# A change to a kernel

A Trainium2 kernel in Tile. Each change is traced through the code before it is run; then its result is given, and at the end why.

## The inputs

From the reference program:

~~~python
D_MODEL = 1024
BATCH = 1
SEQ = 512
DEPTH = 2
CONV_CH = 512
N_HEADS = 8
HEAD_DIM = 64
ATTN_CH = N_HEADS * HEAD_DIM
D_MIX = CONV_CH + ATTN_CH
D_IN = 2 * CONV_CH + 3 * ATTN_CH
CONV_K = 31
GRID_W = 64
WIN_R = 8
WIN_C = 16
Q_CB = 16
N_CB = GRID_W // Q_CB
BAND_C = Q_CB + WIN_C
D_FF = 2816
N_EXPERTS = 8
TOP_K = 2
D_FF_EXPERT = 3584
MOE_BLK = 128
N_DENSE = (DEPTH + 1) // 2
N_MOE = DEPTH // 2
D_PLE = 256
LN_EPS = 1e-5
DEEPNORM_ALPHA = (2.0 * DEPTH) ** 0.25
DEEPNORM_BETA = (8.0 * DEPTH) ** -0.25
kernel_name = "hybrid_conformer_natten_moe_deepnorm_encoder"
_drawn_inputs = setup_inputs
def setup_inputs(seed: int = 0) -> dict:
    key = jax.random.key(seed)
    ks = jax.random.split(key, 32)
    f32 = jnp.float32
    nrm = lambda k, shape, s: jax.random.normal(k, shape, f32) * s
    gain = lambda k, shape: 1.0 + 0.02 * jax.random.normal(k, shape, f32)
    return {
        "x": jax.random.normal(ks[0], (BATCH, SEQ, D_MODEL), f32),
        "p": jax.random.normal(ks[1], (DEPTH, BATCH, SEQ, D_PLE), f32),
        "ln_in_g": gain(ks[2], (D_MODEL,)),
        "ln_in_b": nrm(ks[3], (D_MODEL,), 0.02),
        "w_in": nrm(ks[4], (DEPTH, D_MODEL, D_IN), D_MODEL ** -0.5),
        "b_in": nrm(ks[5], (DEPTH, D_IN), 0.02),
        "conv_w": nrm(ks[6], (DEPTH, CONV_K, CONV_CH), CONV_K ** -0.5),
        "conv_b": nrm(ks[7], (DEPTH, CONV_CH), 0.02),
        "conv_ln_g": gain(ks[8], (DEPTH, CONV_CH)),
        "conv_ln_b": nrm(ks[9], (DEPTH, CONV_CH), 0.02),
        "rpb": nrm(ks[10], (DEPTH, N_HEADS, 2 * WIN_R - 1, 2 * WIN_C - 1), 0.02),
        "w_out": nrm(ks[11], (DEPTH, D_MIX, D_MODEL), D_MIX ** -0.5 * DEEPNORM_BETA),
        "b_out": nrm(ks[12], (DEPTH, D_MODEL), 0.02),
        "ln1_g": gain(ks[13], (DEPTH, D_MODEL)),
        "ln1_b": nrm(ks[14], (DEPTH, D_MODEL), 0.02),
        "ffn_w1": nrm(ks[15], (N_DENSE, D_MODEL, D_FF), D_MODEL ** -0.5),
        "ffn_w3": nrm(ks[16], (N_DENSE, D_MODEL, D_FF), D_MODEL ** -0.5),
        "ffn_w2": nrm(ks[17], (N_DENSE, D_FF, D_MODEL), D_FF ** -0.5 * DEEPNORM_BETA),
        "w_router": nrm(ks[18], (N_MOE, D_MODEL, N_EXPERTS), D_MODEL ** -0.5),
        "moe_w1": nrm(ks[19], (N_MOE, N_EXPERTS, D_MODEL, D_FF_EXPERT), D_MODEL ** -0.5),
        "moe_w3": nrm(ks[20], (N_MOE, N_EXPERTS, D_MODEL, D_FF_EXPERT), D_MODEL ** -0.5),
        "moe_w2": nrm(ks[21], (N_MOE, N_EXPERTS, D_FF_EXPERT, D_MODEL), D_FF_EXPERT ** -0.5 * DEEPNORM_BETA),
        "ple_w": nrm(ks[22], (DEPTH, D_PLE, D_MODEL), D_PLE ** -0.5 * DEEPNORM_BETA),
        "ple_gate_w": nrm(ks[23], (DEPTH, D_MODEL, D_MODEL), D_MODEL ** -0.5),
        "ple_gate_b": nrm(ks[24], (DEPTH, D_MODEL), 0.02),
        "ln2_g": gain(ks[25], (DEPTH, D_MODEL)),
        "ln2_b": nrm(ks[26], (DEPTH, D_MODEL), 0.02),
    }
def setup_inputs(seed=0):
    import zlib
    import numpy as np
    out = dict(_drawn_inputs(seed))
    spreads = {}
    factors = {'b_in': 6.306,
     'conv_b': 4.451,
     'conv_ln_g': 4.884,
     'conv_ln_b': 6.48,
     'rpb': 52.245,
     'ple_gate_b': 24.908,
     'b_out': 3.021}
    for name, (base, spread) in spreads.items():
        noise = np.random.default_rng([zlib.crc32(name.encode()), seed]).standard_normal(out[name].shape)
        drawn = base * np.exp(spread * noise) if base else spread * noise
        out[name] = __import__('jax').numpy.asarray(drawn.astype(out[name].dtype))
    for name, factor in factors.items():
        out[name] = (out[name] * factor).astype(out[name].dtype)
    return out
~~~

## The kernel

This version passes the check below. Parts that the changes do not touch are left out, as marked.

~~~python
from contextlib import ExitStack
import numpy as np
import concourse.bass as bass
import concourse.tile as tile
from concourse import mybir
from concourse._compat import with_exitstack
from concourse.masks import make_identity
F32 = mybir.dt.float32
F32R = mybir.dt.float32r
F16 = mybir.dt.float16
I32 = mybir.dt.int32
U32 = mybir.dt.uint32
AF = mybir.ActivationFunctionType
OP = mybir.AluOpType
# ... lines 15 to 17 left out
P = 128
T = 512
TB = T // P
D = 1024
KD = D // P
DEPTH = 2
CH = 512
CB = CH // P
NH = 8
KW = 31
# ... lines 28 to 31 left out
NCB = GW // QC
# ... lines 33 to 36 left out
NE = 8
FE = 3584
EPS = 1e-5
ALPHA = (2.0 * DEPTH) ** 0.25
NEG = -1.0e30
C_BIN, C_CW, C_CB, C_CG, C_CLB, C_L1G, C_L1B, C_L2G, C_L2B, C_N = 0, 20, 144, 148, 152, 156, 164, 172, 180, 188
# ... lines 43 to 45 left out
def encoder_kernel(ctx: ExitStack, tc: tile.TileContext, A: dict, out: bass.AP, dbg=None):
# ... lines 47 to 49 left out
    const = ctx.enter_context(tc.tile_pool(name="const", bufs=1))
    small = ctx.enter_context(tc.tile_pool(name="small", bufs=4))
    res = ctx.enter_context(tc.tile_pool(name="res", bufs=1))
# ... lines 53 to 55 left out
    def mm_tile(shape=None):
        return psum.tile(shape or [P, 512], F32, tag="mm", name="mm", bufs=6)
    def tp_tile(shape=None):
        return psum.tile(shape or [P, 4, P], F32, tag="tp", name="tp", bufs=2)
    R = [res.tile([P, D], F32, name=f"R{t}") for t in range(TB)]
    for tb in range(TB):
        nc.sync.dma_start(R[tb], A["x"][0, tb * P:(tb + 1) * P, :])
    cols = const.tile([P, DEPTH * C_N + 16], F32, name="cols")
# ... lines 64 to 70 left out
    def col(i, base, k=0):
        c = i * C_N + base + k
        return cols[:, c:c + 1]
    def bcast_row(dst, row):
        n = row.shape[-1]
        nc.sync.dma_start(dst, bass.AP(tensor=row.tensor, offset=row.offset, ap=[[0, P], [1, n]]))
    def split(hi, lo, src, eng=None):
        nc.scalar.activation(hi, src, AF.Copy)
        (eng or nc.vector).tensor_tensor(lo, src, hi.bitcast(F32), op=OP.subtract)
    def mm3(o, lh, ll, rh, rl, start, stop):
        nc.tensor.matmul(o, lhsT=lh, rhs=rh, start=start, stop=False)
        nc.tensor.matmul(o, lhsT=lh, rhs=rl, start=False, stop=False)
        nc.tensor.matmul(o, lhsT=ll, rhs=rh, start=False, stop=stop)
    dense = ExitStack()
    whl = dense.enter_context(tc.tile_pool(name="whl", bufs=3))
    tpool = dense.enter_context(tc.tile_pool(name="tpool", bufs=4))
    def unit():
        return tpool.tile([P, 2, 4, T], F32R, tag="T", name="T")
    def kslice(w, r0, nk, c0, n):
        return w[r0:r0 + nk * P, c0:c0 + n].rearrange("(k p) c -> p k c", p=P)
    class Stream:
        def __init__(self):
            self.specs, self.ready = [], []
        def add(self, a, b, *pieces):
            self.specs.append((a, b, pieces))
        def issue(self, eng=None):
            if not self.specs:
                return
            a, b, pieces = self.specs.pop(0)
            raw = wraw.tile([P, 2048], F32, tag="raw", name="raw")[:, :a * b].rearrange("p (a b) -> p a b", b=b)
            n = b // len(pieces)
            for q, src in enumerate(pieces):
                nc.sync.dma_start(raw[:, :, q * n:(q + 1) * n], src)
            hi = whl.tile([P, 2048], F32R, tag="hi", name="hi")[:, :a * b].rearrange("p (a b) -> p a b", b=b)
            lo = whl.tile([P, 2048], F32R, tag="lo", name="lo")[:, :a * b].rearrange("p (a b) -> p a b", b=b)
            split(hi, lo, raw, eng)
            self.ready.append((hi, lo))
        def next(self):
            return self.ready.pop(0)
    st = Stream()
    FG = ((0, 8), (8, 8), (16, 6))
    for i in range(DEPTH):
        w = A["w_in"][i]
        for h in range(2):
            st.add(4, 512, kslice(w, h * 512, 4, 2048, 512))
        for c in range(4):
            st.add(KD, 256, kslice(w, 0, KD, c * P, P), kslice(w, 0, KD, CH + c * P, P))
            st.add(KD, 256, kslice(w, 0, KD, 1024 + c * P, P), kslice(w, 0, KD, 1536 + c * P, P))
        for ch in range(2):
            for r0 in (512, 0):
                st.add(4, 512, kslice(A["w_out"][i], r0, 4, ch * 512, 512))
        for ch in range(2):
            for h in range(2):
                st.add(4, 512, kslice(A["ple_gate_w"][i], h * 512, 4, ch * 512, 512))
        if i % 2 == 0:
            for f0, nf in FG:
                for f in range(f0, f0 + nf):
                    st.add(KD, 256, kslice(A["ffn_w1"][0], 0, KD, f * P, P), kslice(A["ffn_w3"][0], 0, KD, f * P, P))
                for ch in range(2):
# ... lines 130 to 140 stand in the diff
                nc.vector.bn_stats(s6[:, h], x[:, h * 512:(h + 1) * 512])
            mv = small.tile([P, 2], F32, name="mv")
            nc.vector.bn_aggr(mv, s6)
            ve = small.tile([P, 1], F32, name="ve")
            nc.vector.tensor_scalar(ve, mv[:, 1:2], EPS, None, op0=OP.add)
            rs = small.tile([P, 1], F32, name="rs")
# ... lines 147 to 190 stand in the diff
        for k in range(nk):
            mm3(ps, uh[:, k0 + k, ts], ul[:, k0 + k, ts], w[0][:, k], w[1][:, k], start and k == 0, stop and k == nk - 1)
# ... lines 193 to 199 stand in the diff
            for tb in range(TB):
                if h == 0 and tb == TB - 1 and middle is not None:
                    middle()
                tok_block(pss[tb], tb, hT[h], 0, 4, w, h == 0, h == 1)
# ... lines 204 to 210 stand in the diff
            ap = es.enter_context(tc.tile_pool(name=f"attn{i}", bufs=1))
            vd = dram.tile([T, CH], F32, name=f"vd{i}")
            vb = ap.tile([P, CH], F32, name="vb", tag="u", bufs=3)
            bcast_row(vb, A["b_in"][i, 2048:2560])
            for tb in range(TB):
                vt = ap.tile([P, CH], F32, name="vt", tag="w2k", bufs=4)
                nc.vector.tensor_tensor(vt, vps[tb], vb, op=OP.add)
                nc.sync.dma_start(vd[tb * P:(tb + 1) * P, :], vt)
# ... lines 219 to 224 stand in the diff
            ma_h, ma_l = mixa[:, 0], mixa[:, 1]
            def load_v(hp):
                v = ap.tile([P, NCB, 2, P], F32, name="v", bufs=2)
                for j in range(NCB):
                    for ih in range(2):
                        src = vd[:, :].rearrange("(r c) n -> r c n", c=GW)[ih * 4:ih * 4 + 4, BAND0[j]:BAND0[j] + BAND, hp * P:(hp + 1) * P]
                        nc.sync.dma_start(v[:, j, ih], src)
                vb_hp[hp] = v
            class Tile:
                pass
            def load_bias(t):
                t.E = ap.tile([P, 2, 256], F32, name="E", bufs=2)
                nc.sync.dma_start(t.E, A["bias"][i, t.hp, t.j])
# ... lines 238 to 252 stand in the diff
                for s in range(2):
                    nc.scalar.activation(t.S[:, s], t.S[:, s], AF.Exp, bias=nm[:, s:s + 1], accum_out=sm[:, s:s + 1])
                t.sm = sm
            def stage_b(t):
                pt = tp_tile()
                for s in range(2):
                    for ih in range(2):
                        nc.tensor.transpose(pt[:, 2 * s + ih], t.S[:, s, ih * P:(ih + 1) * P], ident)
                t.pT = ap.tile([P, 4, P], F32, name="pT", bufs=2)
                nc.scalar.activation(t.pT, pt, AF.Copy)
                t.rc = small.tile([P, 2], F32, name="rc")
                nc.vector.reciprocal(t.rc, t.sm)
            def stage_c(t):
                po = mm_tile([P, 2, 64])
                for s in range(2):
                    for ih in range(2):
                        nc.tensor.matmul(po[:, s], lhsT=t.pT[:, 2 * s + ih], rhs=vb_hp[t.hp][:, t.j, ih, s * 64:(s + 1) * 64],
                                         start=ih == 0, stop=ih == 1)
                t.o = ap.tile([P, 2, 64], F32, name="o", bufs=2)
                nc.vector.tensor_tensor(t.o, po, t.rc[:, :, None].to_broadcast([P, 2, 64]), op=OP.mult)
            def stage_d(t):
                pt = tp_tile([P, P])
                nc.tensor.transpose(pt, t.o.rearrange("p a b -> p (a b)"), ident)
                pv = pt.rearrange("p (r c) -> p r c", c=QC)
                mh = ma_h[:, t.hp].rearrange("p (r c) -> p r c", c=GW)[:, :, t.j * QC:(t.j + 1) * QC]
                ml = ma_l[:, t.hp].rearrange("p (r c) -> p r c", c=GW)[:, :, t.j * QC:(t.j + 1) * QC]
                nc.scalar.activation(mh, pv, AF.Copy)
                nc.vector.tensor_tensor(ml, pv, mh.bitcast(F32), op=OP.subtract)
            def slot(main=None, light=False):
                for t in list(pipe):
                    t.age += 1
                    if t.age == 2:
                        stage_b(t)
                    elif t.age == 3:
                        stage_c(t)
# ... lines 288 to 294 stand in the diff
                    if taps_p:
                        taps_p.pop(0)()
                if main is not None:
                    main()
                if ready:
                    t = ready.pop(0)
                    stage_a(t)
                    pipe.append(t)
                    t.age = 0
                    if ready:
                        load_bias(ready[0])
            def hblock(w, c0, evac):
                o = mm_tile()
                def half(h):
                    def f():
                        th, tl = hT[h][:, 0], hT[h][:, 1]
                        for q in range(4):
                            k = 4 * h + q
                            mm3(o, w[0][:, k, c0:c0 + P], w[1][:, k, c0:c0 + P], th[:, q], tl[:, q], k == 0, k == KD - 1)
# ... lines 314 to 316 left out
                for h in range(2):
                    slot(half(h), light=c0 == 0)
            def glu(cb):
                w = st.next()
                st.issue(nc.gpsimd)
                at = ap.tile([P, T], F32, name="at", tag="w2k", bufs=4)
                tg = ap.tile([P, T], F32, name="tg", tag="w2k", bufs=4)
                u = ap.tile([P, T + 30], F32, name="u", tag="u", bufs=3)
                nc.gpsimd.memset(u[:, :15], 0.0)
                nc.gpsimd.memset(u[:, T + 15:], 0.0)
                hblock(w, 0, lambda o: nc.scalar.activation(at, o, AF.Identity, scale=0.5, bias=hbias[:, cb:cb + 1]))
                hblock(w, P, lambda o: nc.scalar.activation(tg, o, AF.Tanh, scale=0.5, bias=hbias[:, 4 + cb:5 + cb]))
                nc.vector.scalar_tensor_tensor(out=u[:, 15:T + 15], in0=tg, scalar=1.0, in1=at, op0=OP.add, op1=OP.mult)
                y = acc[cb]
                cw = lambda t: col(i, C_CW, cb * KW + t)
# ... lines 332 to 344 stand in the diff
                w = st.next()
                st.issue(nc.gpsimd if hp < 3 else None)
                load_v(hp)
                q = ap.tile([P, T], F32, name="q", bufs=1)
                k = ap.tile([P, T], F32, name="k", bufs=1)
                hblock(w, 0, lambda o: nc.vector.tensor_scalar(
                    q.rearrange("p (j r c) -> p r j c", r=ROWS, c=QC), o.rearrange("p (r j c) -> p r j c", r=ROWS, c=QC),
                    col(i, C_BIN, 8 + hp), 0.125, op0=OP.add, op1=OP.mult))
                hblock(w, P, lambda o: nc.scalar.activation(k, o, AF.Identity, bias=col(i, C_BIN, 12 + hp)))
                qk[hp] = (q, k)
                for j in range(NCB):
# ... lines 356 to 359 left out
                    ready.append(t)
# ... lines 361 to 363 left out
            wo = [st.next()]
            pso = [[None] * TB, [None] * TB]
            def part(ch, tbs, hps):
                def f():
                    for tb in tbs:
                        if pso[ch][tb] is None:
                            pso[ch][tb] = mm_tile()
                        ts = slice(tb * P, (tb + 1) * P)
                        for hp in hps:
                            mm3(pso[ch][tb], ma_h[:, hp, ts], ma_l[:, hp, ts], wo[ch][0][:, hp], wo[ch][1][:, hp], hp == 0, False)
                return f
            for hp in range(3):
                slot(part(0, (0, 1), (hp,)))
            while ready or pipe:
# ... lines 378 to 383 stand in the diff
            for cb in range(CB):
                nc.tensor.matmul(pm, lhsT=onesm, rhs=acc[cb], start=cb == 0, stop=cb == CB - 1)
            pvr = tp_tile([P, 4])
            sqs = []
            for cb in range(CB):
                nc.vector.tensor_tensor(acc[cb], acc[cb], pm, op=OP.subtract)
                sq = ap.tile([P, T], F32, name="sq", tag="w2k", bufs=4)
                nc.scalar.activation(sq, acc[cb], AF.Square)
                sqs.append(sq)
            part(0, (0, 1), (3,))()
            part(0, (2, 3), (0,))()
            for tb in range(TB):
                for cb in range(CB):
                    nc.tensor.matmul(pvr[:, tb:tb + 1], lhsT=sqs[cb][:, tb * P:(tb + 1) * P], rhs=onesm[:, :1],
                                     start=cb == 0, stop=cb == CB - 1)
            ve = small.tile([P, 4], F32, name="ve4")
            nc.vector.tensor_scalar(ve, pvr, EPS, None, op0=OP.add)
            rs = small.tile([P, 4], F32, name="rs4")
            nc.gpsimd.tensor_tensor(rs, ve, neghalf, op=OP.pow)
            part(0, (2,), (1, 2, 3))()
            pr = tp_tile([P, T])
            for tb in range(TB):
                nc.tensor.matmul(pr[:, tb * P:(tb + 1) * P], lhsT=rs[:, tb:tb + 1].to_broadcast([P, P]), rhs=ident,
                                 start=True, stop=True)
            st.issue()
            wc = st.next()
            part(0, (3,), (1, 2, 3))()
            for cb in range(CB):
                nc.vector.tensor_tensor(acc[cb], acc[cb], pr, op=OP.mult)
                nc.scalar.activation(acc[cb], acc[cb], AF.Silu, scale=col(i, C_CG, cb), bias=col(i, C_CLB, cb))
# ... lines 414 to 418 left out
            for tb in range(TB):
                tok_block(pso[0][tb], tb, mixc, 0, 4, wc, False, True)
                add_res(0, tb, pso[0][tb])
            wc = st.next()
# ... lines 423 to 428 left out
    def add_res(ch, tb, ps):
        x = R[tb][:, ch * 512:(ch + 1) * 512]
        nc.vector.tensor_tensor(x, x, ps, op=OP.add)
    class Ple:
        def __init__(self, work, i, hT):
            self.work, self.i, self.hT = work, i, hT
            pr = work.tile([P, TB, DPLE], F32, name="pr", tag="w4k", bufs=2)
            nc.sync.dma_start(pr, A["p"][i, 0].rearrange("(t p) c -> p t c", p=P))
            self.u = work.tile([P, 2, 4, T], F32R, name="U", tag="U", bufs=1)
            self.pT, self.wp = self.u[:, :, 0:2], self.u[:, :, 2:4]
            for k in range(2):
                pt = tp_tile()
                for tb in range(TB):
                    nc.tensor.transpose(pt[:, tb], pr[:, tb, k * P:(k + 1) * P], ident)
                v = pt.rearrange("p a b -> p (a b)")
                nc.scalar.activation(self.pT[:, 0, k], v, AF.Copy)
                nc.vector.tensor_tensor(self.pT[:, 1, k], v, self.pT[:, 0, k].bitcast(F32), op=OP.subtract)
            self.gb = work.tile([P, D], F32, name="gb", tag="bo", bufs=1)
            bcast_row(self.gb, A["ple_gate_b"][i])
        def half(self, ch):
# ... lines 449 to 467 stand in the diff
            gs = [unit() for _ in range((nf + 3) // 4)]
            for f in range(f0, f0 + nf):
                w = st.next()
                ps = []
                for s in range(2):
                    o = mm_tile()
                    for k in range(KD):
                        th, tl = hT[k // 4][:, 0], hT[k // 4][:, 1]
                        mm3(o, w[0][:, k, s * P:(s + 1) * P], w[1][:, k, s * P:(s + 1) * P], th[:, k % 4], tl[:, k % 4], k == 0, k == KD - 1)
                    ps.append(o)
                    if s == 0:
                        st.issue()
                gu = gs[(f - f0) // 4]
                gh, gl = gu[:, 0, (f - f0) % 4], gu[:, 1, (f - f0) % 4]
                s1 = work.tile([P, T], F32, name="s1", tag="w2k", bufs=3)
                nc.scalar.activation(s1, ps[0], AF.Silu)
                nc.vector.tensor_tensor(s1, s1, ps[1], op=OP.mult)
                nc.scalar.activation(gh, s1, AF.Copy)
                nc.vector.tensor_tensor(gl, s1, gh.bitcast(F32), op=OP.subtract)
            for ch in range(2):
                if f0 == 16 and ch == 1:
                    break
                pss = [mm_tile() for _ in range(TB)]
                nchunk = (nf + 3) // 4
                for c in range(nchunk):
                    w = st.next()
                    for tb in range(TB):
                        tok_block(pss[tb], tb, gs[c], 0, min(4, nf - 4 * c), w, c == 0, c == nchunk - 1)
                        if tb == 0:
                            st.issue()
                for tb in range(TB):
                    add_res(ch, tb, pss[tb])
        w = pair_chunks()
        def block(tb):
            ps = mm_tile()
# ... lines 503 to 509 stand in the diff
            nc.sync.dma_start(out[tb * P:(tb + 1) * P, :], R[tb])
# ... lines 511 to 521 stand in the diff
    arm = const.tile([P, NE], I32, name="arm")
    first = const.tile([P, NE], I32, name="first")
# ... lines 524 to 530 stand in the diff
            lg = mm_tile([P, NE])
            ts = slice(tb * P, (tb + 1) * P)
            for k in range(KD):
                for s in range(2):
                    nc.tensor.matmul(lg, lhsT=hT[k // 4][:, s, k % 4, ts].bitcast(F32), rhs=wr[:, k], start=k == 0 and s == 0,
                                     stop=k == KD - 1 and s == 1)
            ls = rt.tile([P, NE], F32, name="ls", bufs=2)
            nc.vector.tensor_copy(ls, lg)
            v8 = rt.tile([P, 8], F32, name="v8", bufs=2)
            nc.vector.max(v8, ls)
            i8 = rt.tile([P, 8], U32, name="i8", bufs=2)
# ... lines 542 to 551 stand in the diff
            es = rt.tile([P, 1], F32, name="es", bufs=2)
            nc.scalar.activation(ed, ed, AF.Exp, accum_out=es)
            er = rt.tile([P, 1], F32, name="er", bufs=2)
            nc.vector.reciprocal(er, es)
            nc.vector.tensor_scalar(gate[:, tb], ed, er, None, op0=OP.mult)
            sels.append(sel)
            ohs.append(oh)
        for tb in range(TB):
            pp = mm_tile([P, NE])
            for b in range(tb + 1):
                nc.tensor.matmul(pp, lhsT=before if b == tb else ones, rhs=sels[b], start=b == 0, stop=b == tb)
            pos = rt.tile([P, NE], F32, name="pos", bufs=4)
            nc.vector.tensor_scalar(pos, pp, 1.0, None, op0=OP.add)
            nc.vector.tensor_tensor(slot[:, tb], pos, sels[tb], op=OP.mult)
            nc.vector.tensor_scalar(slot[:, tb], slot[:, tb], -1.0, None, op0=OP.add)
            poss.append(pos)
        pc = mm_tile([P, NE])
        for b in range(TB):
            nc.tensor.matmul(pc, lhsT=ones, rhs=sels[b], start=b == 0, stop=b == TB - 1)
        cnt = rt.tile([P, NE], F32, name="cnt")
        nc.vector.tensor_copy(cnt, pc)
        af = rt.tile([P, NE], F32, name="af")
        nc.vector.tensor_scalar(af, cnt, float(NV[0]), None, op0=OP.is_gt)
        for n in NV[1:-1]:
            nc.vector.scalar_tensor_tensor(out=af, in0=cnt, scalar=float(n), in1=af, op0=OP.is_gt, op1=OP.add)
        nc.vector.tensor_copy(arm, af)
        start = rt.tile([P, NE], F32, name="start")
        nc.vector.memset(start[:, 0:1], 0.0)
        for e in range(1, NE):
            nc.vector.tensor_tensor(start[:, e:e + 1], start[:, e - 1:e], cnt[:, e - 1:e], op=OP.add)
        nc.vector.tensor_copy(first, start)
        for tb in range(TB):
# ... lines 584 to 591 left out
    def moe(mo):
        WS, XS = 1024.0, 16.0
        h16 = mo.tile([P, 2, TB, D], F16, name="h16")
        for q in range(2):
            raw = wraw.tile([P, 2048], F32, tag="raw", name="raw").rearrange("p (a b) -> p a b", b=D)
            nc.sync.dma_start(raw, hdram[q * 256:(q + 1) * 256, :].rearrange("(a p) d -> p a d", p=P))
            hi, lo = h16[:, 0, 2 * q:2 * q + 2], h16[:, 1, 2 * q:2 * q + 2]
# ... lines 599 to 601 left out
        nc.gpsimd.iota(iota, pattern=[[1, T]], base=0, channel_multiplier=0, allow_small_or_imprecise_dtypes=True)
        def mload(a, src):
            raw = wraw.tile([P, 2048], F32, tag="raw", name="raw")[:, :a * 256].rearrange("p (a b) -> p a b", b=256)
            nc.sync.dma_start(raw, src)
            hi = mo.tile([P, 2048], F16, tag="whi", name="whi", bufs=4)[:, :a * 256].rearrange("p (a b) -> p a b", b=256)
            lo = mo.tile([P, 2048], F16, tag="wlo", name="wlo", bufs=4)[:, :a * 256].rearrange("p (a b) -> p a b", b=256)
# ... lines 608 to 610 left out
        def expert(e, n, row):
            w1, w3, w2 = A["moe_w1"][0, e], A["moe_w3"][0, e], A["moe_w2"][0, e]
            nf = FE // P
            S = mo.tile([P, TB, T], F16, name="S", tag="S")
# ... lines 615 to 631 left out
            def mmf(o, hi, lo, x, k, c, start, stop):
                cs = slice(c * P, (c + 1) * P)
# ... lines 634 to 636 left out
            for c in range(nf // 2):
                wa = mload(KD, kslice(w1, 0, KD, c * 256, 256))
                wb = mload(KD, kslice(w3, 0, KD, c * 256, 256))
                for f in range(2):
                    ps = []
# ... lines 642 to 653 left out
            for d in range(4):
                ps = [mm_tile([P, n]) for _ in range(2)]
                for q in range(4):
                    hi, lo = mload(7, kslice(w2, q * 7 * P, 7, d * 256, 256))
                    for c in range(2):
                        for k in range(7):
                            f = 7 * q + k
                            mmf(ps[c], hi, lo, (G[:, 0, f], G[:, 1, f]), k, c, f == 0, f == nf - 1)
                yT = []
                for c in range(2):
                    y = mo.tile([P, T], F32, name="yT", tag="yT", bufs=4)[:, :n]
                    nc.scalar.activation(y, ps[c], AF.Copy, scale=1.0 / (WS * XS))
                    yT.append(y)
                for b in range(0, n, P):
                    m = min(P, n - b)
                    pt = tp_tile([P, 256])
                    for c in range(2):
                        nc.tensor.transpose(pt[:m, c * P:(c + 1) * P], yT[c][:, b:b + m], ident)
                    Y = mo.tile([P, 256], F32, name="Y", tag="Y", bufs=4)
                    nc.vector.tensor_copy(Y[:m], pt[:m])
                    nc.gpsimd.dma_start(ydram[bass.ds(row + b, m), d * 256:(d + 1) * 256], Y[:m])
        for e in range(NE):
            v = nc.values_load(arm[0:1, e:e + 1], min_val=0, max_val=len(NV) - 1)
            row = nc.values_load(first[0:1, e:e + 1], engines=[mybir.EngineType.Pool], min_val=0, max_val=2 * T)
            for a, _ in enumerate(tc.Switch(v, len(NV))):
                if NV[a]:
                    expert(e, NV[a], row)
    def finish(work):
        gr = work.tile([P, D], F32, name="gr")
        br = work.tile([P, D], F32, name="br")
        bcast_row(gr, A["ln2_g"][1])
        bcast_row(br, A["ln2_b"][1])
        for tb in range(TB):
            x = R[tb]
            for s in range(2):
                y = work.tile([P, D], F32, name="y", bufs=4)
# ... lines 690 to 696 stand in the diff
            nc.vector.bn_aggr(mv, st)
            ve = small.tile([P, 1], F32, name="ve")
            nc.vector.tensor_scalar(ve, mv[:, 1:2], EPS, None, op0=OP.add)
            rs = small.tile([P, 1], F32, name="rs")
            nc.gpsimd.tensor_tensor(rs, ve, neghalf[:, :1], op=OP.pow)
            xn = work.tile([P, D], F32, name="xn", bufs=2)
            nc.vector.tensor_scalar(xn, x, mv[:, 0:1], rs, op0=OP.subtract, op1=OP.mult)
            nc.vector.tensor_tensor(xn, xn, gr, op=OP.mult)
            nc.vector.tensor_tensor(xn, xn, br, op=OP.add)
            nc.sync.dma_start(out[tb * P:(tb + 1) * P, :], xn)
# ... lines 707 to 762 stand in the diff
    dense.close()
    if stop:
        if stop == "e_1":
            dump()
        return
    with tc.tile_pool(name="moe", bufs=1) as mo:
        moe(mo)
    with tc.tile_pool(name="fin", bufs=1) as work:
        finish(work)
def _cols(x, n):
    return np.ascontiguousarray(x.reshape(n, P).T)
def _host(inputs):
    f = {k: np.asarray(v) for k, v in inputs.items()}
    parts = []
    for i in range(DEPTH):
        parts += [_cols(f["b_in"][i], 20),
                  f["conv_w"][i].reshape(KW, CB, P).transpose(2, 1, 0).reshape(P, CB * KW),
                  _cols(f["conv_b"][i], 4), _cols(f["conv_ln_g"][i], 4), _cols(f["conv_ln_b"][i], 4),
                  _cols(f["ln1_g"][i], 8), _cols(f["ln1_b"][i], 8), _cols(f["ln2_g"][i], 8), _cols(f["ln2_b"][i], 8)]
    parts += [_cols(f["ln_in_g"], 8), _cols(f["ln_in_b"], 8)]
    a = {"cols": np.ascontiguousarray(np.concatenate(parts, axis=1))}
    rpb = f["rpb"]
    pad = np.full((DEPTH, NH, 15, 1), NEG, rpb.dtype)
# ... lines 786 to 790 left out
    bias = np.empty((DEPTH, NH // 2, NCB, P, 2, 256), rpb.dtype)
# ... lines 792 to 822 left out
~~~

## The check

Each version is built for the chip and then run in the instruction-level simulator with its race detector on. The run must end, and the outputs must be finite and agree with the reference within bounds. A version can fail by a data race, a semaphore race, a deadlock, NaN or inf, wrong values, a read of memory that it has not written, or a refusal by the build. The simulator fills memory that was never written with NaN and refuses most reads of bytes that still belong to an earlier tile. Tile gives a tile its slot at its first write; tiles of one tag take their slots in the order in which the code first writes them, while other ready work may be reordered; a deadlock over slots is found when the kernel is built. The race detector takes semaphore waits and drains, with what follows from them, as order. Queue order serves between TensorE's matmuls and transposes, except in the row-tile case below; on another engine it does not order a compute instruction's write after an earlier compute instruction's read, whatever the distance. It also counts as data races, when nothing orders them, two engines on one PSUM bank and 32-partition quadrant, reads included; two matmuls from different row tiles of one tiling mode into one bank and quadrant; and two Pool instructions in which different Q7 cores both read or both write the same 16 partitions, the cores being counted from each operand's start partition. A wait on an engine's compute instruction covers its earlier compute instructions. Most reads of SBUF or PSUM bytes last written under another tensor's name are refused, padding included.

## Change 1, to the kernel above

~~~diff
--- before.py
+++ after.py
@@ -130,11 +130,9 @@
                     for c in range(0, nf, 4):
                         st.add(min(4, nf - c), 512, kslice(A["ffn_w2"][0], (f0 + c) * P, min(4, nf - c), ch * 512, 512))
     class LayerNorm:
-        def __init__(self, work, gcol, bcol, hT, rowg, rowb, after=None):
-            self.a = (work, gcol, bcol, hT, rowg, rowb, after)
-            self.xn = {}
-        def stats(self, tb):
-            work, rowg, rowb, after = self.a[0], self.a[4], self.a[5], self.a[6]
+        def __init__(self, work, gcol, bcol, hT, bufs=2):
+            self.work, self.gcol, self.bcol, self.hT, self.xn, self.bufs = work, gcol, bcol, hT, {}, bufs
+        def norm(self, tb):
             x = R[tb]
             s6 = small.tile([P, 2, 6], F32, name="s6")
             for h in range(2):
@@ -147,44 +145,38 @@
             nc.gpsimd.tensor_tensor(rs, ve, neghalf[:, :1], op=OP.pow)
             nm = small.tile([P, 1], F32, name="nmr")
             nc.vector.scalar_tensor_tensor(out=nm, in0=mv[:, 0:1], scalar=-1.0, in1=rs, op0=OP.mult, op1=OP.mult)
-            xn = work.tile([P, D], F32, name="xn", tag="w4k", bufs=2)
+            xn = self.work.tile([P, D], F32, name="xn", tag="w4k", bufs=self.bufs)
             nc.scalar.activation(xn, x, AF.Identity, scale=rs, bias=nm)
-            nc.gpsimd.tensor_tensor(x, xn, rowg, op=OP.mult)
-            nc.gpsimd.tensor_tensor(x, x, rowb, op=OP.add)
-            if after is not None:
-                after(tb)
             self.xn[tb] = xn
+        def rows(self, g, b, extra=None):
+            self.rg = self.work.tile([P, D], F32, name="rg", tag="rg", bufs=1)
+            self.rb = self.work.tile([P, D], F32, name="rb", tag="rb", bufs=1)
+            bcast_row(self.rg, g)
+            bcast_row(self.rb, b)
+            if extra is not None:
+                bo = self.work.tile([P, D], F32, name="bo", tag="bo", bufs=1)
+                bcast_row(bo, extra)
+                nc.gpsimd.tensor_scalar(self.rg, self.rg, ALPHA, 0.0, op0=OP.mult, op1=OP.add)
+                nc.gpsimd.tensor_scalar(self.rb, self.rb, ALPHA, 0.0, op0=OP.mult, op1=OP.add)
+                nc.gpsimd.tensor_tensor(self.rb, self.rb, bo, op=OP.add)
+        def update(self, tb):
+            nc.gpsimd.tensor_tensor(R[tb], self.xn[tb], self.rg, op=OP.mult)
+            nc.gpsimd.tensor_tensor(R[tb], R[tb], self.rb, op=OP.add)
         def turn(self, tb):
-            work, gcol, bcol, hT = self.a[:4]
-            xn = self.xn.pop(tb)
+            xn = self.xn[tb]
             for h in range(2):
                 pt = tp_tile()
                 for q in range(4):
                     k = 4 * h + q
                     nc.tensor.transpose(pt[:, q], xn[:, k * P:(k + 1) * P], ident)
-                full = work.tile([P, 4, P], F32, name="full", tag="w2k", bufs=3)
+                full = self.work.tile([P, 4, P], F32, name="full", tag="w2k", bufs=3)
                 for q in range(4):
                     k = 4 * h + q
-                    nc.scalar.activation(full[:, q], pt[:, q], AF.Identity, scale=gcol(k), bias=bcol(k))
-                hi = hT[h][:, 0, :, tb * P:(tb + 1) * P]
-                lo = hT[h][:, 1, :, tb * P:(tb + 1) * P]
+                    nc.scalar.activation(full[:, q], pt[:, q], AF.Identity, scale=self.gcol(k), bias=self.bcol(k))
+                hi = self.hT[h][:, 0, :, tb * P:(tb + 1) * P]
+                lo = self.hT[h][:, 1, :, tb * P:(tb + 1) * P]
                 nc.vector.tensor_copy(hi, full)
                 nc.vector.tensor_tensor(lo, full, hi.bitcast(F32), op=OP.subtract)
-    def residual_rows(work, g, b, extra, alpha=ALPHA):
-        gA = work.tile([P, D], F32, name="gA", tag="gA", bufs=1)
-        bA = work.tile([P, D], F32, name="bA", tag="bA", bufs=1)
-        bcast_row(gA, g)
-        bcast_row(bA, b)
-        if alpha == 1.0:
-            return gA, bA
-        nc.scalar.activation(gA, gA, AF.Copy, scale=ALPHA)
-        if extra is not None:
-            bo = work.tile([P, D], F32, name="bo", tag="bo", bufs=1)
-            bcast_row(bo, extra)
-            nc.vector.scalar_tensor_tensor(out=bA, in0=bA, scalar=ALPHA, in1=bo, op0=OP.mult, op1=OP.add)
-        else:
-            nc.scalar.activation(bA, bA, AF.Copy, scale=ALPHA)
-        return gA, bA
     def tok_block(ps, tb, un, k0, nk, w, start, stop):
         uh, ul = un[:, 0], un[:, 1]
         ts = slice(tb * P, (tb + 1) * P)
@@ -193,7 +185,7 @@
     def pair_chunks():
         a, b = st.next(), st.next()
         return a, b
-    def half_blocks(hT, done, middle=None):
+    def half_blocks(hT, done, middle=None, eng=None):
         pss = [mm_tile() for _ in range(TB)]
         for h in range(2):
             w = st.next()
@@ -204,7 +196,7 @@
                 if h:
                     done(tb, pss[tb])
                 if tb == 0:
-                    st.issue()
+                    st.issue(eng if h == 0 else None)
         return pss
     def proj_phase(i, hT, vps):
         with ExitStack() as es:
@@ -219,6 +211,8 @@
             hbias = ap.tile([P, 8], F32, name="hbias")
             nc.vector.tensor_scalar(hbias, cols[:, i * C_N:i * C_N + 8], 0.5, None, op0=OP.mult)
             acc = [ap.tile([P, T], F32, name=f"acc{c}") for c in range(CB)]
+            acc2 = ap.tile([P, T], F32, name="part3")
+            nc.gpsimd.memset(acc2, 0.0)
             taps_v, taps_p = [], []
             qk, vb_hp, ready, pipe = {}, {}, [], []
             mixa = unit()
@@ -238,15 +232,16 @@
             def stage_a(t):
                 q, k = qk[t.hp]
                 kv = k.rearrange("p (r c) -> p r c", c=GW)
-                ss = mm_tile([P, 2, 256])
+                ss = [mm_tile([P, 256]) for _ in range(2)]
                 t.S = ap.tile([P, 2, 256], F32, name="S", bufs=3)
                 mx = small.tile([P, 2], F32, name="mx")
                 sm = small.tile([P, 2], F32, name="sm")
                 for s in range(2):
                     hs = slice(s * 64, (s + 1) * 64)
-                    nc.tensor.matmul(ss[:, s], lhsT=q[hs, t.j * P:(t.j + 1) * P],
+                    nc.tensor.matmul(ss[s], lhsT=q[hs, t.j * P:(t.j + 1) * P],
                                      rhs=kv[hs, :, BAND0[t.j]:BAND0[t.j] + BAND], start=True, stop=True)
-                    nc.vector.tensor_tensor_reduce(out=t.S[:, s], in0=ss[:, s], in1=t.E[:, s], scale=1.0, scalar=-3.0e38,
+                for s in range(2):
+                    nc.vector.tensor_tensor_reduce(out=t.S[:, s], in0=ss[s], in1=t.E[:, s], scale=1.0, scalar=-3.0e38,
                                                    op0=OP.add, op1=OP.max, accum_out=mx[:, s:s + 1])
                 nm = small.tile([P, 2], F32, name="nm")
                 nc.vector.tensor_scalar(nm, mx, -1.0, None, op0=OP.mult)
@@ -288,7 +283,7 @@
                     elif t.age == 4:
                         stage_d(t)
                         pipe.remove(t)
-                for _ in range((2 if light else 3) + (2 if pipe else 0)):
+                for _ in range(4 if pipe else 1 if light else 3):
                     if taps_v:
                         taps_v.pop(0)()
                 for _ in range(2):
@@ -332,13 +327,15 @@
                 nc.vector.tensor_scalar(y, u[:, :T], cw(0), col(i, C_CB, cb), op0=OP.mult, op1=OP.add)
                 def tap_v(t):
                     nc.vector.scalar_tensor_tensor(out=y, in0=u[:, t:t + T], scalar=cw(t), in1=y, op0=OP.mult, op1=OP.add)
-                def tap_p(t):
+                def tap_p(t, y):
                     tm = ap.tile([P, T], F32, name="tm", tag="w2k", bufs=4)
                     nc.scalar.activation(tm, u[:, t:t + T], AF.Copy, scale=cw(t))
                     nc.gpsimd.tensor_tensor(y, y, tm, op=OP.add)
                 for t in range(1, KW):
                     if cb == 1:
-                        taps_p.append(lambda t=t: tap_p(t))
+                        taps_p.append(lambda t=t: tap_p(t, y))
+                    elif cb == 3 and t > 17:
+                        taps_p.append(lambda t=t: tap_p(t, acc2))
                     else:
                         taps_v.append(lambda t=t: tap_v(t))
             def qkproj(hp):
@@ -378,6 +375,7 @@
                 slot()
             while taps_v or taps_p:
                 slot()
+            nc.vector.tensor_tensor(acc[3], acc[3], acc2, op=OP.add)
             mixc = unit()
             mh, ml = mixc[:, 0], mixc[:, 1]
             pm = mm_tile()
@@ -449,19 +447,23 @@
             raw = wraw.tile([P, 2048], F32, tag="raw", name="raw")[:, :1024].rearrange("p (a b) -> p a b", b=512)
             nc.sync.dma_start(raw, kslice(A["ple_w"][self.i], 0, 2, ch * 512, 512))
             split(self.wp[:, 0], self.wp[:, 1], raw)
+        def emb(self, tb):
+            ts = slice(tb * P, (tb + 1) * P)
+            pp = mm_tile()
+            for k in range(2):
+                mm3(pp, self.pT[:, 0, k, ts], self.pT[:, 1, k, ts], self.wp[:, 0, k], self.wp[:, 1, k], k == 0, k == 1)
+            self.pp[tb] = pp
         def done(self, ch):
             cs = slice(ch * 512, (ch + 1) * 512)
-            pT, wp = self.pT, self.wp
+            self.pp = {}
             def f(tb, ps):
-                ts = slice(tb * P, (tb + 1) * P)
-                pp = mm_tile()
-                for k in range(2):
-                    mm3(pp, pT[:, 0, k, ts], pT[:, 1, k, ts], wp[:, 0, k], wp[:, 1, k], k == 0, k == 1)
+                if tb not in self.pp:
+                    self.emb(tb)
                 z = self.work.tile([P, 512], F32, name="z", tag="w2k", bufs=3)
                 nc.vector.tensor_tensor(z, ps, self.gb[:, cs], op=OP.add)
-                nc.scalar.activation(z, z, AF.Tanh, scale=0.5)
-                nc.vector.scalar_tensor_tensor(out=z, in0=z, scalar=1.0, in1=pp, op0=OP.add, op1=OP.mult)
-                nc.vector.scalar_tensor_tensor(out=R[tb][:, cs], in0=z, scalar=0.5, in1=R[tb][:, cs], op0=OP.mult, op1=OP.add)
+                nc.scalar.activation(z, z, AF.Sigmoid)
+                nc.vector.tensor_tensor(z, z, self.pp[tb], op=OP.mult)
+                nc.vector.scalar_tensor_tensor(out=R[tb][:, cs], in0=R[tb][:, cs], scalar=ALPHA, in1=z, op0=OP.mult, op1=OP.add)
             return f
     def ffn(work, hT, ln, vnext):
         for g, (f0, nf) in enumerate(FG):
@@ -503,7 +505,6 @@
             tok_block(ps, tb, gs[0], 0, 4, w[0], True, False)
             tok_block(ps, tb, gs[1], 0, 2, w[1], False, True)
             add_res(1, tb, ps)
-            ln.stats(tb)
         return block
     def dump():
         for tb in range(TB):
@@ -511,11 +512,6 @@
     NV = dbg.get("NV", (0, 128, 192, 256, 384, 512))
     iota8 = const.tile([P, NE], F32, name="iota8")
     nc.gpsimd.iota(iota8, pattern=[[1, NE]], base=0, channel_multiplier=0, allow_small_or_imprecise_dtypes=True)
-    before = const.tile([P, P], F32, name="before")
-    nc.gpsimd.memset(before, 1.0)
-    nc.gpsimd.affine_select(out=before, in_=before, pattern=[[1, P]], compare_op=OP.is_gt, fill=0.0, base=0, channel_multiplier=-1)
-    ones = const.tile([P, P], F32, name="ones")
-    nc.vector.memset(ones, 1.0)
     slot = const.tile([P, TB, NE], F32, name="slot")
     gate = const.tile([P, TB, 2], F32, name="gate")
     dest = const.tile([P, TB, 2], I32, name="dest")
@@ -524,7 +520,12 @@
     hdram = dram.tile([T, D], F32, name="hdram")
     ydram = dram.tile([3 * T, D], F32, name="ydram")
     def route(rt, hT):
-        wr = const.tile([P, KD, NE], F32, name="wr")
+        before = rt.tile([P, P], F32, name="before")
+        nc.gpsimd.memset(before, 1.0)
+        nc.gpsimd.affine_select(out=before, in_=before, pattern=[[1, P]], compare_op=OP.is_gt, fill=0.0, base=0, channel_multiplier=-1)
+        ones = rt.tile([P, P], F32, name="ones")
+        nc.gpsimd.memset(ones, 1.0)
+        wr = rt.tile([P, KD, NE], F32, name="wr")
         nc.scalar.dma_start(wr.rearrange("p k e -> p (k e)"), A["router"])
         sels, ohs, poss = [], [], []
         for tb in range(TB):
@@ -542,10 +543,10 @@
             nc.vector.max_index(i8, v8, ls)
             f8 = rt.tile([P, 8], F32, name="f8", bufs=2)
             nc.vector.tensor_copy(f8, i8)
-            oh = const.tile([P, 2, NE], F32, name=f"oh{tb}")
+            oh = rt.tile([P, 2, NE], F32, name=f"oh{tb}")
             for s in range(2):
                 nc.vector.tensor_scalar(oh[:, s], iota8, f8[:, s:s + 1], None, op0=OP.is_equal)
-            sel = const.tile([P, NE], F32, name=f"sel{tb}")
+            sel = rt.tile([P, NE], F32, name=f"sel{tb}")
             nc.vector.tensor_tensor(sel, oh[:, 0], oh[:, 1], op=OP.add)
             ed = rt.tile([P, 2], F32, name="ed", bufs=2)
             nc.vector.tensor_scalar(ed, v8[:, 0:2], v8[:, 0:1], None, op0=OP.subtract)
@@ -690,7 +691,7 @@
                 nc.gpsimd.indirect_dma_start(out=y, out_offset=None, in_=ydram[0:2 * T, :],
                                              in_offset=bass.IndirectOffsetOnAxis(ap=dest[:, tb, s:s + 1], axis=0))
                 nc.vector.scalar_tensor_tensor(out=x, in0=y, scalar=gate[:, tb, s:s + 1], in1=x, op0=OP.mult, op1=OP.add)
-            st = small.tile([P, 2, 6], F32, name="st")
+            st = small.tile([P, 2, 6], F32, name="s6")
             for h in range(2):
                 nc.vector.bn_stats(st[:, h], x[:, h * 512:(h + 1) * 512])
             mv = small.tile([P, 2], F32, name="mv")
@@ -707,56 +708,74 @@
     dense.enter_context(tc.manual_schedule())
     hT = [unit(), unit()]
     with tc.tile_pool(name="ln0", bufs=1) as work:
-        gA, bA = residual_rows(work, A["ln_in_g"], A["ln_in_b"], A["b_out"][0])
         base = DEPTH * C_N
-        ln = LayerNorm(work, lambda k: cols[:, base + k:base + k + 1], lambda k: cols[:, base + 8 + k:base + 9 + k], hT, gA, bA)
+        ln = LayerNorm(work, lambda k: cols[:, base + k:base + k + 1], lambda k: cols[:, base + 8 + k:base + 9 + k], hT, bufs=4)
         for tb in range(TB):
-            ln.stats(tb)
+            ln.norm(tb)
             if tb:
                 ln.turn(tb - 1)
-            if 0 < tb < 3:
+            if tb == 2:
                 st.issue()
-        vps = half_blocks(hT, lambda tb, ps: None, lambda: ln.turn(TB - 1))
+        ln.rows(A["ln_in_g"], A["ln_in_b"], A["b_out"][0])
+        for tb in range(TB - 1):
+            ln.update(tb)
+        st.issue()
+        def middle():
+            ln.turn(TB - 1)
+            ln.update(TB - 1)
+        vps = half_blocks(hT, lambda tb, ps: None, middle)
     for i in range(DEPTH):
         moe_layer = i % 2 == 1
         last_block = proj_phase(i, hT, vps)
         with tc.tile_pool(name=f"mid{i}", bufs=1) as work:
-            gA, bA = residual_rows(work, A["ln1_g"][i], A["ln1_b"][i], None, 1.0 if moe_layer else ALPHA)
             hT = [unit(), unit()]
-            def spill(tb):
-                nc.sync.dma_start(hdram[tb * P:(tb + 1) * P, :], R[tb])
-                nc.scalar.activation(R[tb], R[tb], AF.Copy, scale=ALPHA)
-            ln = LayerNorm(work, lambda k: col(i, C_L1G, k), lambda k: col(i, C_L1B, k), hT, gA, bA, spill if moe_layer else None)
+            ln = LayerNorm(work, lambda k: col(i, C_L1G, k), lambda k: col(i, C_L1B, k), hT)
             ple = Ple(work, i, hT)
+            def after(tb):
+                ln.update(tb)
+                if moe_layer:
+                    nc.sync.dma_start(hdram[tb * P:(tb + 1) * P, :], R[tb])
             for tb in range(TB):
                 last_block(tb)
-                ln.stats(tb)
-                if tb:
+                ln.norm(tb)
+                if tb == 0:
+                    ln.rows(A["ln1_g"][i], A["ln1_b"][i])
+                else:
                     ln.turn(tb - 1)
+                    after(tb - 1)
                 if tb == 1:
                     st.issue()
             ple.half(0)
+            done = ple.done(0)
             def middle():
+                ple.emb(0)
+                ple.emb(1)
                 ln.turn(TB - 1)
+                after(TB - 1)
                 if moe_layer:
                     route(work, hT)
-            half_blocks(hT, ple.done(0), middle)
+            half_blocks(hT, done, middle)
             ple.half(1)
             half_blocks(hT, ple.done(1))
             st.issue()
             if i == 0:
-                gA, bA = residual_rows(work, A["ln2_g"][i], A["ln2_b"][i], A["b_out"][i + 1])
-                ln = LayerNorm(work, lambda k: col(0, C_L2G, k), lambda k: col(0, C_L2B, k), None, gA, bA)
+                ln = LayerNorm(work, lambda k: col(0, C_L2G, k), lambda k: col(0, C_L2B, k), None)
+                ln.rows(A["ln2_g"][i], A["ln2_b"][i], A["b_out"][i + 1])
                 block = ffn(work, hT, ln, None)
-                hT = [unit(), unit()]
-                ln.a = ln.a[:3] + (hT,) + ln.a[4:]
+                ln.hT = hT = [unit(), unit()]
                 for tb in range(TB):
                     block(tb)
-                    if tb:
+                    ln.norm(tb)
+                    if tb == 0:
+                        st.issue()
+                    else:
                         ln.turn(tb - 1)
-                    if tb == 0 or tb == TB - 1:
-                        st.issue()
-                vps = half_blocks(hT, lambda tb, ps: None, lambda: ln.turn(TB - 1))
+                        ln.update(tb - 1)
+                st.issue(nc.gpsimd)
+                def middle():
+                    ln.turn(TB - 1)
+                    ln.update(TB - 1)
+                vps = half_blocks(hT, lambda tb, ps: None, middle)
                 if stop == "ln2_0":
                     dump()
                     break
~~~

### Trace

1. Hunks in diff order.
 - `LayerNorm`: `stats` becomes `norm` and `update`, and `residual_rows` becomes `rows`; `xn` (tag `w4k`) stays live until `update`; new tags `rg`, `rb`; `bo` shared.
 - `half_blocks`: gains `eng`.
 - `proj_phase`: new `acc2` (`part3`, 2 KiB), Pool memset.
 - `stage_a`: two `mm` tiles instead of one.
 - `slot`: tap count per slot changes.
 - `glu`: taps 18 to 30 of `cb == 3` go to Pool into `acc2`, added to `acc[3]` later.
 - `Ple`: `emb` split out, Sigmoid instead of Tanh, ALPHA applied in `done`.
 - `ffn`: `ln.stats` leaves.
 - `route`: `before`, `ones`, `wr`, `oh`, `sel` move from `const` to `rt`.
 - `finish`: `st` takes the name `s6`.
 - Driver: new order of norm, turn, update, issue and `emb`.

2. Values of R. At ln0, `rows` with extra gives rg = ALPHA*g and rb = ALPHA*b + b_out[0], so `update` gives ALPHA*LN + b_out, as before. The two `tensor_scalar` lines on Pool use SBUF operands with immediates, so no PSUM is involved. In mid, `rows` has no extra, so R is the plain norm. Moe layer: `after` sends R to `hdram` unscaled, as `spill` did before its scaling. `done` then writes `R*ALPHA + z` once per column half, ch 0 and ch 1. Both `add_res` in `ffn` and `finish` come later, so ALPHA touches only the norm. The gate 0.5*(tanh(z/2)+1) equals sigmoid(z). Values agree.

3. Can `xn` run out of slots? ln0 has bufs=4 for four tiles. In mid, bufs=2 with `pr` in the same tag. `pr` is written and transposed first; xn0 takes the free slot, xn1 takes `pr`'s. At tb=1 come `ln.turn(0)` and `after(0)`, which contains `update(0)`, before `ln.norm(2)` at tb=2. xn3 needs xn1, whose `update(1)` comes at tb=2. The last one, `after(TB - 1)`, is in `middle` and nothing new in `w4k` follows before it. In the ffn tail the order is the same: norm(1), turn(0), update(0), norm(2). No later release is needed by an earlier write.

4. Tags `rg`, `rb`, `bo`, one buffer each. The second `ln.rows` for i=0 comes after both `half_blocks`; the old `rg` was last read in `after(3)`, and `gb` (tag `bo`) last in `done(1)`. All earlier in the code, so the waits resolve.

5. Stream counts. ln0 before: issues at tb=1 and 2. After: tb=2 and one after the updates, still two ahead of `half_blocks`. Mid: one at tb=1, unchanged. ffn tail before: tb=0 and tb=3; after: tb=0 and one after the loop. Tail slots: the pair `w` holds two of three `hi` slots up to `block(3)`, the tb=0 issue takes the third, and the last issue follows `block(3)`. Its Pool subtract reads SBUF only. Nothing in the `half_blocks` calls passes `eng`.

6. PSUM in `stage_a`. q and k rows 0:64 and 64:128 are different row tiles. They now write `ss[0]` and `ss[1]`, separate tiles and so separate banks; the Trainium skill (TensorE: Matmul, PSUM) asks only that different row tiles not hit one bank and quadrant at once. Count of `mm`: during `glu` one `o`, `po` one, `ss` two: 4 of 6. During the tail: pso 2, po 1, ss 2: 5 of 6. `tensor_tensor_reduce` has one PSUM input, `ss[s]`, and `t.E` in SBUF.

7. PSUM with `emb`. `half_blocks` makes four names, but `middle` runs at h=0, tb=3, before pss[3] is written. Live: pss 0 to 2 and pp 0 and 1, five. `route` then needs a sixth for `lg`. Would lg of tb=1 need another? lg of tb=0 is released by `nc.vector.tensor_copy(ls, lg)`, which comes first in the code; the pos tiles and `pc` likewise have their readers at once. The passing version ran nine such tiles beside three live pss, so a freed slot is taken, not a fixed rotation. Then pss[3] takes the sixth. At h=1, done(0) uses pp[0] and frees two; tb=1 likewise; tb=2 calls `emb(2)` with four free. No cycle.

8. Is `pp` built from right data? `ple.half(0)` writes wp before `done` and `half_blocks`; `half(1)` rewrites wp only after all four `done(0)` calls. `self.pp = {}` is set when `ple.done(0)` is called, before `middle`, and again at `ple.done(1)`, so no stale entry for ch 1. Each bank of pp is read by VectorE alone.

9. Taps and tag `u` (3 slots: vb, u0, u1, then u2 over vb, u3 over u0). Lines 361 to 363 are left out; the stream order gives glu, qkproj alternately. u0 has 30 taps. qkproj(0), pipe empty: 1+1+3+3 = 8, leaves 22. glu(1): 1, then 4, 4, 4 once the pipe fills: leaves 9. qkproj(1): 5, 1, 0. u0 is free well before glu(3). u1 has 30 Pool taps at two per slot: four slots of qkproj(1) leave 22, glu(2) 14, qkproj(2) 6. u3 needs only u0's slot. The rest drain in later slots, at the latest in `while taps_v or taps_p`.

10. `acc2`. Memset covers all [P, T] before any tap. `tap_p(t, acc2)` uses its own `u` and `cw` closures; t = 18..30 go there, 1..17 stay on VectorE, and t=0 sets y: 31 taps, none twice. The final add stands after the drain loop and before the `pm` matmuls. `tm` shares `w2k` of four with at and tg, leaving two.

11. `route` moves. Writers are in `route` under the new names: memset then `affine_select` on Pool over the same partitions start 0, memset `ones`, DMA `wr`. `slot`, `gate`, `dest`, `arm`, `first` stay in `const`, so `moe` and `finish` still find them after mid closes. Lines 584 to 591 are left out, but lie inside `route`, where `oh` is alive. In `finish`, `s6` has the same shape.

12. Space in the projection phase. part3 adds 2048 bytes. Leaving `const`: 512+512+256, four oh of 64, four sel of 32, 1664 in all, and the `st` tag of `small` goes too. The growth is near zero. ln0 gets 8 KiB more for xn, about 34 KiB against about 51 KiB for the attention pool, so it sets no new peak.

13. Races on R: Pool `update` writes R after VectorE `bn_stats` and ScalarE `xn` read it, and the `hdram` DMA reads R before `done` writes it. These are tile accesses that the scheduler gives semaphores to. `update` reads xn, not R, so later `add_res` order is right.

14. Weighing: no step leads to a failure. The riskiest new access is `ple.emb(0)` and `ple.emb(1)` beside `route`, six `mm` banks filled exactly; it is closed by `middle` running before pss[3] is first written and by `tensor_copy(ls, lg)`. The forecast is a pass, with residual doubt over left-out lines.

Verdict before the run: it passes the check (chance of passing: 84 in 100).

### Result

The version passed the check.

## Why change 1 passed

A near version deadlocked:

~~~text
DeadlockException: Deadlock detected!
Tile E_1629 (needed by I-1630, InstDMACopy from kernel.py::230) is waiting for a slot of tag 'E' (without tag= or offset=, a tile's tag is its name) of pool 'attn0' (bufs=2); all of that tag's slots are held by E_1571, E_1602.
Tile acc2_434 (needed by I-1452, InstActivation from kernel.py::337) is waiting for a slot of tag 'acc2' (without tag= or offset=, a tile's tag is its name) of pool 'attn0' (bufs=1); all of that tag's slots are held by acc2_432.
If the tiles on a line above must be live at the same time, raise bufs= for their tag or give some of them another tag.
  line 838, in kernel: with tile.TileContext(nc) as tc:
~~~

From that version to this one (the hunks that bear on the fault; 10 others are left out):

~~~diff
--- before.py
+++ after.py
@@ -212,5 +212,6 @@
             nc.vector.tensor_scalar(hbias, cols[:, i * C_N:i * C_N + 8], 0.5, None, op0=OP.mult)
             acc = [ap.tile([P, T], F32, name=f"acc{c}") for c in range(CB)]
-            acc2 = ap.tile([P, T], F32, name="acc2")
+            acc2 = ap.tile([P, T], F32, name="part3")
+            nc.gpsimd.memset(acc2, 0.0)
             taps_v, taps_p = [], []
             qk, vb_hp, ready, pipe = {}, {}, [], []
@@ -334,8 +336,5 @@
                         taps_p.append(lambda t=t: tap_p(t, y))
                     elif cb == 3 and t > 17:
-                        if t == 18:
-                            taps_p.append(lambda t=t: nc.scalar.activation(acc2, u[:, t:t + T], AF.Copy, scale=cw(t)))
-                        else:
-                            taps_p.append(lambda t=t: tap_p(t, acc2))
+                        taps_p.append(lambda t=t: tap_p(t, acc2))
                     else:
                         taps_v.append(lambda t=t: tap_v(t))
~~~

The place where this change could most easily break is the name of the new accumulator. `acc = [ap.tile([P, T], F32, name=f"acc{c}") for c in range(CB)]` already makes a tile named `acc2`, which is `acc[2]`. The message states the rule: without `tag=` or `offset=`, a tile's tag is its name. The pool has `bufs=1`.

The near version wrote `acc2 = ap.tile([P, T], F32, name="acc2")`, so two tiles shared one slot. Its message shows this: `acc2_434`, needed by the `InstActivation` I-1452, waits while `acc2_432` holds the slot. That instruction is likely the `t == 18` tap, the new tile's first write there, and `acc2_432` is likely `acc[2]`.

`acc[2]` is still read by the `onesm` matmuls, the subtraction of `pm` and the `Silu` pass. All of these stand after `nc.vector.tensor_tensor(acc[3], acc[3], acc2, op=OP.add)`, which needs the new tile, and under `tc.manual_schedule()` VectorE keeps its subtraction from `acc[2]` behind that add, so the slot could not come free. The line about `E_1629` is likely a consequence: the printed lines change nothing in `load_bias`, and its tag has two buffers in both versions.

`name="part3"` gives the tile its own tag and slot. The added `nc.gpsimd.memset(acc2, 0.0)` gives the first `tap_p(t, acc2)` written zeros to read; taps 18 to 30 then accumulate once each. The memset alone under the old name would still share the slot (not run).

On a chip. No chip run of this version is shown, and a pass in the simulator leaves that open.

The trace in hindsight. The forecast was right. No step reached the decisive point. Step 10 checked the memset, the 13 Pool taps and the final add, and step 12 counted the new 2 KiB. Neither compared the tile's name with `name=f"acc{c}"`, although step 1 wrote down both `acc2` and `part3`.

Step 13 is false in "`update` reads xn, not R": its second line, `nc.gpsimd.tensor_tensor(R[tb], R[tb], self.rb, op=OP.add)`, reads R. Step 7 names "the pos tiles" among the `mm` tiles of `route`; `pos` is an SBUF tile from `rt`, and the `mm` tile that it reads is `pp`. Its count of nine is right.

The pass settles the doubts over the six `mm` banks around `emb` and `route`, the `w4k` slots and the stream order, as far as the simulator goes. Step 9 rested partly on left-out lines near the `ready` list, and step 11 on the left-out end of `route`.

To carry over. When a change adds a tile without `tag=` to a pool with `bufs=1`, compare its name with every name in that pool, those built by an f-string in a loop included, and check whether both tiles must live at once.
